# A change to a kernel

A Trainium2 kernel in raw Bass. Each change is traced through the code before it is run; then its result is given, and at the end why.

## The inputs

From the reference program:

~~~python
D_MODEL = 1024
BATCH = 1
SEQ = 256
DEPTH = 2
MIX_WIDTH = D_MODEL
GDN_HEADS = 4
GDN_HEAD_DIM = 128
GDN_WIDTH = GDN_HEADS * GDN_HEAD_DIM
GDN_CONV = 4
GDN_CHUNK = 64
NSA_HEADS = 8
NSA_KV_HEADS = 2
NSA_HEAD_DIM = 64
NSA_WIDTH = NSA_HEADS * NSA_HEAD_DIM
NSA_KV_WIDTH = NSA_KV_HEADS * NSA_HEAD_DIM
CMP_LEN = 32
CMP_STRIDE = 16
CMP_HIDDEN = 2 * NSA_HEAD_DIM
SEL_BLOCK = 64
N_SELECT = 16
WINDOW = 512
Q_BLOCK = 128
ROPE_THETA = 500000.0
ROT_DIM = NSA_HEAD_DIM // 4
D_FF = 2816
N_ADA = 9
NORM_EPS = 1e-6
IN_SIZES = (3 * GDN_WIDTH, GDN_WIDTH, GDN_HEADS, GDN_HEADS,
            NSA_WIDTH, NSA_KV_WIDTH, NSA_KV_WIDTH, NSA_KV_WIDTH,
            NSA_KV_WIDTH, NSA_KV_WIDTH, NSA_KV_WIDTH, 3 * NSA_HEADS)
IN_WIDTH = sum(IN_SIZES)
N_MIXERS = 2
N_META = 16
BLOCK = 128
EPS = 1e-6
NEG_INF = -1e30
FOX_HEADS = 16
FOX_HEAD_DIM = D_MODEL // FOX_HEADS
FOX_IN = 3 * D_MODEL + FOX_HEADS
FOX_FORGET_BIAS = 2.0
HG_HEADS = 8
HG_KEY_DIM = 128
N_GROUPS = 4
TOP_K = 2
def setup_inputs(seed=0):
    out = dict(first_inputs(seed))
    for name, value in second_inputs(seed + 1).items():
        if name != "x":
            out[name + "_2"] = value
    return out
def setup_inputs(seed=0):
    import zlib
    import numpy as np
    out = dict(_drawn_inputs(seed))
    spreads = {}
    factors = {'norm_g': 2.789,
     'gdn_norm_g': 5.031,
     'cmp_pe_k': 4.696,
     'nsa_norm_g': 4.081,
     'fox_norm_2': 3.613,
     'fox_b_f_2': 2.75,
     'fox_q_norm_2': 4.021,
     'fox_k_norm_2': 7.068,
     'hg_norm_2': 3.996,
     'hg_b_f_2': 64.0,
     'hg_lb_logits_2': 2.976,
     'hg_o_norm_2': 14.468,
     'moe_b_grp_2': 23.765,
     'moe_b_rt_2': 16.221,
     'moe_norm_2': 6.003}
    for name, (base, spread) in spreads.items():
        noise = np.random.default_rng([zlib.crc32(name.encode()), seed]).standard_normal(out[name].shape)
        drawn = base * np.exp(spread * noise) if base else spread * noise
        out[name] = jnp.asarray(drawn.astype(out[name].dtype))
    for name, factor in factors.items():
        out[name] = (out[name] * factor).astype(out[name].dtype)
    return out
~~~

## The kernel

This version passes the check below. Parts that the changes do not touch are left out, as marked.

~~~python
from contextlib import ExitStack
import numpy as np
import concourse.bass as bass
from concourse import mybir
P = 128
D = 1024
KC = D // P
T1 = 256
META = 16
T2 = T1 + META
DEPTH = 2
NADA = 9 * D // P
# ... lines 13 to 15 left out
NE = 32
W = 64
SLOTS = 2 * T2
# ... lines 19 to 24 left out
RING = 8
COLS = 256
SLAB = KC * COLS
NEG = -1e30
KT2 = ((0, META), (META, P), (META + P, P))
# ... lines 30 to 39 left out
    at, out = 0, {}
# ... lines 41 to 44 left out
CONST, NCONST = layout([("ident", P), ("ones", P), ("upper", P), ("negrow", T2), ("strict", P), ("blk64", P),
# ... lines 46 to 63 left out
    for at, layer, first in (((0, 0), 0, ADA_PART), ((0, 1), 1, 0), ((1, 0), 1, FFN_SHARE)):
# ... lines 65 to 75 left out
def slab_plan(stages):
    out = []
    for st in stages:
        if st[0] == "ada":
            out += [("ada", st[1], s, "pe") for s in range(st[2], st[3])]
        elif st[0] == "ffn":
            out += [("gate", st[1], st[2], 0, "pe"), ("up", st[1], st[2], 0, "pe")]
            for s in range(FFN_STEPS):
# ... lines 84 to 86 left out
                layer, lo, hi = ada_share(st[1], st[2], s)
# ... lines 88 to 120 left out
def arrivals(plan):
    count, out = [0] * RING, []
    for i in range(len(plan)):
        slot = i % RING - (1 if i and paired(plan, i - 1) else 0)
# ... lines 125 to 217 left out
def slab_array(s, a):
    k = s[0]
    part = lambda w, i, at=0: rows(w[:, at + i * COLS:at + (i + 1) * COLS], KC)
# ... lines 221 to 320 left out
        assert key not in seen, key
# ... lines 322 to 324 left out
def build(nc, ap, stages, marks):
    plan = slab_plan(stages)
    free, arrive = releases(plan), arrivals(plan)
    with ExitStack() as ctx:
        sb = lambda name, shape, dt=F32: ctx.enter_context(nc.sbuf_tensor(name, shape, dt))
        sem = lambda name: ctx.enter_context(nc.semaphore(name))
        def twice(name, shape):
            with nc.sbuf_tensor(name, shape, F32) as plain:
# ... lines 333 to 349 left out
        ps = ctx.enter_context(nc.psum_tensor("ps", [P, 8, 512], F32))
        col = lambda name, i=0, n=1: vec[:, VEC[name][0] + i:VEC[name][0] + i + n]
        cst = lambda name, i=0, n=P: const[:, CONST[name][0] + i:CONST[name][0] + i + n]
        ident, ones, upper = cst("ident"), cst("ones"), cst("upper")
        eps = cst("eps", 0, 1)
        def view(at, *shape, whole=arena):
            n = int(np.prod(shape))
            v = whole[:, at:at + n]
            if len(shape) == 1:
                return v
            names = "abcd"[:len(shape)]
            return v.rearrange(f"p ({' '.join(names)}) -> p {' '.join(names)}", **dict(zip(names, shape)))
# ... lines 362 to 371 left out
        slot_loaded = [sem(f"slot{i}_loaded") for i in range(RING)]
        def slab_here(eng, i):
            slot, value = arrive[i]
            eng.wait_ge(slot_loaded[slot], value)
# ... lines 376 to 409 left out
        def stepper(engine, l=None, path="sparse"):
            eng = {"pe": nc.tensor, "act": nc.scalar, "dve": nc.vector}[engine]
            name = (lambda e: e + "_step") if l is None else (lambda e: f"{path}_{e}{l}")
            def mark(ins, *key):
                marks.put(name(engine), key)
                ins.then_inc(s[name(engine)], 1)
            def await_(other, *key):
                eng.wait_ge(s[name(other)], marks.value(name(other), key))
# ... lines 418 to 420 left out
        bank = lambda i, n=512: ps[:, i, 0:n]
        xs = lambda n: x[:, :, T2 - n:T2]
        QI, QO, ZS, NQK, VC, KC2, VT, SMALL = 0, 3108, 6180, 7204, 8996, 9252, 10276, 10788
        UU, PPP, LO = 0, 1024, 2048
        KCMP, HC, VCMP, CB = SMALL + 264, 11108, 11168, 11296
        VB, KBE, KD, DECT, LL, QE, TT, OT, NW, STATE, VN = (11300, 12324, 13348, 14372, 15396, 16420, 17444, 18468,
# ... lines 427 to 449 left out
        before = lambda q, e: sum(j[4] == e for j in jobs[:job_at[q]])
# ... lines 451 to 489 left out
        RT, GT, GTT, GSEL, GBC = 0, 480, 576, 848, 1392
        MM, OH, POS, PRD, STARTS, CNT, INTS = 1936, 2032, 2224, 2320, 2512, 2544, 2580
        XE, PM, PRQ, ROWS, HTOK, XS, SILE, HTE, HIDE, YSB, GE, GTMP = (2620, 3644, 5276, 5470, 6560, 9632, 14496, 15008,
# ... lines 493 to 497 left out
        POSQ, SLOT, SLQ, GATE = GBC, RT + 392, RT + 398, RT + 404
# ... lines 499 to 508 left out
        part = lambda at, *shape: view(at, *shape, whole=arena_parts)
# ... lines 510 to 544 left out
        def _(pe):
# ... lines 546 to 548 left out
            def slab_in(i):
                slot, at = arrive[i]
                pe.wait_ge(slot_loaded[slot], at if trip[0] is None else trip[0] * (24 // RING * 16) + at)
# ... lines 552 to 596 left out
            def gdn(q, l):
# ... lines 598 to 629 left out
                tri, uu, pp, lo = view(TT, 8, P), view(UU, 8, P), view(PPP, 8, P), view(LO, 8, P)
                for lev in range(LEVELS):
                    for t in range(2):
                        await_("dve", q, "lo", lev, t)
# ... lines 634 to 705 left out
            def nsa_rope(q, l):
                nqk = view(NQK, 7, T1)
                for j in range(7):
                    mm = nc.tensor.matmul(ps[:, 4 + j // 2, j % 2 * T1:j % 2 * T1 + T1], cst("rope"), nqk[:, j],
# ... lines 710 to 721 left out
            def attention(q, st):
# ... lines 723 to 742 left out
                def turn(n):
# ... lines 744 to 749 left out
                    for e in range(2):
                        for c, (k0, kn, _) in enumerate(vv[e]):
# ... lines 752 to 754 left out
                def values(n):
# ... lines 756 to 763 left out
                    for e in range(2):
                        for c, (k0, kn, v) in enumerate(vv[e]):
# ... lines 766 to 777 left out
            def turn_outputs(q, st):
                for i, (at, qn) in enumerate(KT1):
# ... lines 780 to 788 left out
            def fox_sum(q, d):
                await_("act", q, "fsq", d)
                fox_bank7(q, f"s{d}")
                mark(nc.tensor.matmul(bank(7, T2), cst("blk64"), sq[:, d % 8, :], start=True, stop=True), q, "fss", d)
            def fox_turn(q, c):
                await_("dve", q, "o", c // 2 * 6 + 5)
                fox_bank7(q, f"t{c}")
                for i, (at, qn) in enumerate(KT2):
# ... lines 797 to 799 left out
            def fox_logits(q):
                for t, (at, size) in enumerate(KT2):
# ... lines 802 to 805 left out
            def fox_forget(q):
                lf = view(LF, 3, FOXH)
                await_("dve", q, "lf", 2)
                for t, (at, size) in enumerate(KT2):
                    for u in range(t + 1):
                        un = KT2[u][1]
# ... lines 812 to 814 left out
                for t, (at, size) in enumerate(KT2):
                    for u in range(t + 1):
                        un = KT2[u][1]
# ... lines 818 to 820 left out
            def hg_scan(q, st, slab, job):
                sc, kd, kdt, stt = view(HSC, 8, P), view(HKD, 8, P), view(HKDT, 8, P), view(HST, 8, P)
                qeb, hv = view(HQE, 8, P), view(HV, 3, D)
                hq, hk = view(HQ, KC, T2), view(HK, KC, T2)
                for t, (at, n) in enumerate(KT2):
# ... lines 826 to 891 left out
            def token_rows(q, g):
                half, t = divmod(g, 3)
                at, size = KT2[t]
                if g == 5:
                    await_("dve", q, "lg")
                for i in range(4):
                    mm = nc.tensor.transpose(ps[0:size, g, i * P:(i + 1) * P], h[:, 4 * half + i, at:at + size], ident)
                mark(mm, q, "htok", g)
            def sort_tokens(q, l):
                m3 = view(MM, 3, NE)
                await_("dve", q, "m")
                for u in range(3):
                    un = KT2[u][1]
                    mm = nc.tensor.matmul(ps[:, 7, 0:NE], ones[0:un], m3[0:un, u], start=(u == 0), stop=(u == 2))
                mark(mm, q, "count")
                for t in range(3):
                    for u in range(t + 1):
                        un = KT2[u][1]
                        mm = nc.tensor.matmul(ps[:, 6, NE * t:NE * t + NE], (upper if u == t else ones)[0:un], m3[0:un, u],
                                              start=(u == 0), stop=(u == t))
# ... lines 912 to 923 stand in the diff
                        for w, rows_of in enumerate((hi, lo)):
                            mm = nc.tensor.matmul(bank(banks[k % 4], T2), rows_of[0:size, t, k * P:(k + 1) * P],
                                                  pm[0:size, t, half * T2:(half + 1) * T2], start=(t == 0 and w == 0),
                                                  stop=(t == 2 and w == 1))
                    mark_at(mm, q, "xs", half, k)
            def slot_rows(q):
                await_("dve", q, "gates")
                for t, (at, size) in enumerate(KT2):
                    for v, c in enumerate((SLQ, SLQ + 1, GATE, GATE + 1)):
# ... lines 933 to 936 left out
            def sparse_pe(q, l, slab):
                mark2, await2 = stepper("pe", l)
                xe, hte, hide = view(XE, 2, KC, W), view(HTE, 2, 2 * P), view(HIDE, 2, 2, P)
                ysb, ge = view(YSB, 2, 512), view(GE, 2, T2)
                def up_part(e, k):
                    if k == 0:
                        await2("act", "xe", e)
                        if e >= 2:
                            await2("dve", "hte", e - 2)
                    for hh in range(2):
                        slab_here(pe, slab + up_at(e, k, hh))
                    for c in range(4):
                        for hh in range(2):
                            wt = slab_view(slab + up_at(e, k, hh), 4)
                            mm = nc.tensor.matmul(ps[W * hh:W * hh + W, e % 2, :], xe[:, e % 2, 4 * k + c], wt[:, c],
                                                  start=(k == 0 and c == 0), stop=(k == 1 and c == 3))
                    mm.then_inc(s["xu"], 1)
                def turn(e):
                    await2("dve", "hte", e)
                    if e:
                        await2("dve", "hide", e - 1)
                    for j in range(2):
                        mm = nc.tensor.transpose(ps[:, 2, j * P:(j + 1) * P], hte[:, e % 2, j * P:(j + 1) * P], ident)
                    mark2(mm, "turn", e)
                def down_part(e):
                    await2("dve", "hide", e)
                    if e:
                        await2("act", "ysb", e - 1)
                    for hh in range(2):
                        slab_here(pe, slab + down_at(e, hh))
                        wt = slab_view(slab + down_at(e, hh), 2)
                        for j in range(2):
                            for dh in range(2):
                                mm = nc.tensor.matmul(ps[W * dh:W * dh + W, 3, :], hide[:, e % 2, j, W * hh:W * hh + W],
# ... lines 971 to 973 left out
                def combine(e):
                    if e == 0:
                        for k in range(4, KC):
                            await2("act", q, "xs", 1, k)
                    await2("act", "ysb", e)
                    await2("dve", "ge", e)
                    for i in range(4):
                        n = 8 * e + 2 * i
                        if n >= 4:
                            pe.wait_ge(s["moe_x"], MOE_ADDS * l + 2 * (n - 2))
                        for dh in range(2):
                            rows64 = slice(W * dh, W * dh + W)
# ... lines 986 to 993 stand in the diff
                        up_part(e + 1, 0)
# ... lines 995 to 1005 stand in the diff
            def route(q, l, h_at):
                wr = col("wr", l * KC * 36, KC * 36).rearrange("p (k n) -> p k n", k=KC)
                for k in range(KC):
# ... lines 1009 to 1013 left out
                for t, at in enumerate((0, META, META + P)):
# ... lines 1015 to 1019 left out
            def dense_pe(q, l, slab):
                steps = 2 * NE
                mark2, await2 = stepper("pe", l, "dense")
                def up(k):
                    ex, hh = divmod(k, 2)
# ... lines 1025 to 1042 left out
                def down(k):
                    ex, hh = divmod(k, 2)
# ... lines 1045 to 1061 left out
                def step(k):
                    if k + 1 < steps:
                        if (k + 1) % 2 == 0:
# ... lines 1065 to 1072 stand in the diff
                mark2(mm, "gt")
                spread_gates(0)
                up(0)
# ... lines 1076 to 1081 left out
                    trip[0] = None
                for k in range(steps - 8, steps):
                    step(k)
# ... lines 1085 to 1091 stand in the diff
                    dense_pe(q, l, slab)
                with pe.Else():
                    sparse_pe(q, l, slab)
# ... lines 1095 to 1118 left out
            def ada_cols(n, j):
                pe.wait_ge(s["ada_acc"], n + 1)
                pick = cst("sel", 0, 1) if n < ADA_PART else ones[:, 0:1]
# ... lines 1122 to 1125 left out
            def mix_cols(q, st, lo, hi):
                for j in range(lo, hi):
                    ada_cols(ada_before(q) + j, j)
            def share_cols(st, step, n, m):
                _, lo, hi = ada_share(st[1], st[2], step)
                if hi > lo:
                    pe.wait_ge(s["ada_col"], m)
                    for j in range(hi - lo):
                        ada_cols(n + j, j)
                return n + hi - lo, m + (hi > lo)
# ... lines 1136 to 1139 left out
            def up_split(t, i, n, first=False, h_at=None):
                for f in range(2):
# ... lines 1142 to 1144 left out
                    for j in range(2):
                        if f == 0:
                            pe.wait_ge(s["w_lo"], split_at[i + j] + 1)
                        hi, lo = hi_slab(i + j), low_view(i + j)
                        cols = slice(f * P, (f + 1) * P)
                        for k in range(KC):
                            if h_at is not None and f == 0 and j == 0:
                                pe.wait_ge(s["h_lo"], h_at + k + 1)
                            mm = thirds(ps[:, u % 3, j * T1:j * T1 + n], hi[:, k, cols], lo[:, k, cols], hh_hi[:, k],
                                        hh_lo[:, k], k == 0, k == KC - 1)
                    mm.then_inc(s["up_done"], 1)
            def down_split(q, t, i, n, a):
                hi, lo = hi_slab(i, 2), low_view(i, 2)
                pe.wait_ge(s["hid_done"], 2 * t + 2)
                pe.wait_ge(s["w_lo"], split_at[i] + 1)
                for d in range(KC):
                    cols = slice(d * P, (d + 1) * P)
                    for f in range(2):
                        mm = thirds(ps[:, 3 + d // 2, d % 2 * T1:d % 2 * T1 + n], hi[:, f, cols], lo[:, f, cols],
# ... lines 1164 to 1170 left out
            for q, st in enumerate(stages):
# ... lines 1172 to 1191 left out
                if st[0] == "ffn":
# ... lines 1193 to 1195 left out
                    for a in range(FFN_STEPS):
# ... lines 1197 to 1203 left out
                        _, lo, hi = ada_share(st[1], st[2], a)
                        slab += 1 + hi - lo
# ... lines 1206 to 1281 left out
        def _(act):
# ... lines 1283 to 1290 left out
            def split_hi(i):
# ... lines 1292 to 1296 left out
                nc.scalar.copy(hi_slab(i), slab_view(i)).then_inc(s["w_hi"], 1)
# ... lines 1298 to 1300 left out
            def gdn(q, l):
# ... lines 1302 to 1340 left out
                for lev in range(LEVELS):
                    for t in range(2):
# ... lines 1343 to 1345 left out
                        mark(nc.scalar.copy(pp[:, 4 * t:4 * t + 4], ps[:, t, :].rearrange("p (a n) -> p a n", a=4)),
# ... lines 1347 to 1356 left out
                mark(nc.scalar.copy(vn[:, 0:4], four(2)), q, "vn", 0)
                await_("pe", q, "state")
                mark(nc.scalar.copy(st1, four(4)), q, "state")
                await_("pe", q, "o", 0)
                mark(nc.scalar.copy(ot[:, :, 0:P], four(5)), q, "ot", 0)
                await_("pe", q, "vn", 1)
                mark(nc.scalar.copy(vn[:, 4:8], four(3)), q, "vn", 1)
                await_("pe", q, "o", 1)
                mark(nc.scalar.copy(ot[:, :, P:T1], four(6)), q, "ot", 1)
# ... lines 1366 to 1373 left out
            def nsa_blocks(q, l, job):
# ... lines 1375 to 1377 left out
                for c, src in enumerate((nqk[:, 4], view(VC, T1))):
                    for g in range(2):
                        nc.scalar.copy(kc2[0:64, c, g, :], src[64 * g:64 * g + 64, :])
                        ins = nc.scalar.copy(kc2[64:128, c, g, 0:T1 - 1], src[64 * g:64 * g + 64, 1:T1])
                mark(ins, q, "kc2")
            def attention(q, st):
# ... lines 1384 to 1397 left out
                def copy(n):
                    br, i, j = units[n]
                    _, _, vv, tiles, keys = attn_operands(st, br, i, j)
                    qn = tiles[i][1]
                    await_("pe", q, "turn", n)
                    if n >= 2:
                        await_("pe", q, "pv", n - 2)
                    for e in range(2):
                        c = 0
                        if vv[e][0][1] < P:
                            kn = vv[e][0][1]
                            ins = nc.scalar.copy(pt[0:kn, n % 2, e, 0:qn], turn_bank(st, e, 0, qn)[0:kn])
                            c = 1
                        if c < len(vv[e]):
                            m = len(vv[e])
                            ins = nc.scalar.copy(pt[:, n % 2, e, c * P:m * P], turn_bank(st, e, c * P, m * P))
                    mark(ins, q, "pt", n)
                return exp, copy
# ... lines 1416 to 1422 left out
            def take_outputs(q, st):
                for i, (at, qn) in enumerate(KT1):
# ... lines 1425 to 1438 left out
            def value_in(q, job, i):
                idx = stage_jobs(("fox",))[i][1]
                act.wait_ge(s["proj_done"], job + i + 1)
                size = KT2[idx[1]][1]
                nc.scalar.copy(view(FV, 3, D)[0:size, idx[1], idx[0] * COLS:(idx[0] + 1) * COLS],
                               ps[0:size, (job + i) % 2, 0:COLS]).then_inc(s["proj_act"], 1)
            def fox_forget(q):
                a, b = view(LF + 48, 3, FOXH), view(LF + 96, 3, FOXH)
                for t, (at, size) in enumerate(KT2):
                    await_("dve", q, "fabs", t)
                    mark(nc.scalar.activation(b[0:size, t], b[0:size, t], ACT.Exp), q, "fe", t)
                for t, (at, size) in enumerate(KT2):
# ... lines 1451 to 1455 left out
            def fox_output(q, c):
                await_("pe", q, "y_att", c)
                mark(nc.scalar.copy(view(FY, KC, T2)[:, c], bank(7, T2)), q, "y_att", c)
            def hg_act(q, job, st):
# ... lines 1460 to 1463 left out
                def take(i):
# ... lines 1465 to 1471 left out
                    elif kind == "hv":
                        size = KT2[idx[1]][1]
                        ins = nc.scalar.copy(view(HV, 3, D)[0:size, idx[1], idx[0] * COLS:(idx[0] + 1) * COLS],
                                             ps[0:size, (job + i) % 2, 0:COLS])
                    else:
                        ins = nc.scalar.copy(hgt[:, idx], src)
# ... lines 1478 to 1480 left out
                nc.scalar.preload_act_table_set("natural_log_exp_and_others")
# ... lines 1482 to 1486 left out
                for t, (at, n) in enumerate(KT2):
# ... lines 1488 to 1504 left out
                    for k, i in enumerate(range(*hg_jobs[t])):
# ... lines 1506 to 1508 left out
                    if t:
                        await_("pe", q, "hs", t, 5)
                        for c in (0, 64):
                            nc.scalar.copy(sc[c:c + 32, :, c + 32:c + 64],
                                           ps[c:c + 32, 2, 0:256].rearrange("p (h n) -> p h n", h=8))
                        await_("pe", q, "hs", t, 6)
                        nc.scalar.copy(sc[0:64, :, 64:128], ps[0:64, 3, :].rearrange("p (h n) -> p h n", h=8))
                    wide = min(n, 32)
                    await_("dve", q, "hacc", t, min(levels, 5) - 1)
                    for c in range(0, n, wide):
                        ins = nc.scalar.copy(sc[c:c + wide, :, c:c + wide], near[c:c + wide, :, 0:wide])
                    mark(ins, q, "hsum", t)
                    if t < 2:
# ... lines 1522 to 1524 left out
                        for b in range(2):
                            ins = nc.scalar.copy(kdt[0:n, 4 * b:4 * b + 4],
# ... lines 1527 to 1532 left out
                    for b in range(2):
                        ins = nc.scalar.copy(ho[:, 4 * b:4 * b + 4, at:at + n],
                                             ps[:, 6 + b, :].rearrange("p (a n) -> p a n", a=4)[:, :, 0:n])
                    mark(ins, q, "ho", t)
                nc.scalar.preload_act_table_set("natural_log_exp_and_others")
                await_("act", q, "ho", 2)
                for b in range(2):
                    mark(nc.scalar.activation(sq[:, 4 * b:4 * b + 4], ho[:, 4 * b:4 * b + 4], ACT.Square), q, "hosq", b)
                for c in range(KC):
                    await_("pe", q, "hon", c)
# ... lines 1543 to 1551 stand in the diff
                    mark_at(nc.scalar.copy(xs[:, k, half * T2:(half + 1) * T2], bank(banks[k % 4], T2)), q, "xs", half, k)
            def sparse_act(q, l):
                mark2, await2 = stepper("act", l)
                sile, ysb = view(SILE, 2, 2 * P), view(YSB, 2, 512)
                def gather(e):
                    at = act.value_load(expert_at(e), min_val=0, max_val=SLOTS)
                    if e >= 2:
                        act.wait_ge(s["xu"], 2 * NE * l + 2 * (e - 1))
                    mark2(nc.scalar.copy(view(XE, 2, KC, W)[:, e % 2], view(XS, KC, SLOTS + W)[:, :, bass.ds(at, W)]),
                          "xe", e)
                def silu_e(e):
                    act.wait_ge(s["xu"], 2 * NE * l + 2 * e + 2)
                    if e >= 2:
                        await2("dve", "hte", e - 2)
                    mark2(nc.scalar.activation(sile[:, e % 2], ps[:, e % 2, 0:STEP], ACT.Silu), "sile", e)
                def take_y(e):
                    act.wait_ge(s["xd"], 2 * NE * l + 2 * e + 2)
# ... lines 1569 to 1581 stand in the diff
                        silu_e(e + 1)
                    take_y(e)
            def route(q, l):
                await_("pe", q, "lgt")
                mark(nc.scalar.copy(view(GSEL, T2)[0:36], ps[0:36, 4, 0:T2]), q, "lgt")
                hi = part(HTOK, 3, D)
                for g in range(6):
                    half, t = divmod(g, 3)
# ... lines 1590 to 1595 stand in the diff
                mark(nc.scalar.activation(view(PAIR, 3), view(PAIR, 3), ACT.Exp), q, "pair")
            def dense_act(q, l):
                steps = 2 * NE
                mark2, await2 = stepper("act", l, "dense")
                def gates(e):
                    w(f"gb_ps{l}", e + 1, 4)
                    nc.scalar.copy(view(GBC, 2, T2)[:, e % 2], bank(6, T2)).then_inc(s[f"gb_ready{l}"], 1)
# ... lines 1603 to 1616 left out
                await2("pe", "gt")
                mark2(nc.scalar.copy(view(GTT, T2)[0:NE], ps[0:NE, 7, 0:T2]), "gtt")
# ... lines 1619 to 1623 left out
                        step(k)
                    trip[0] = None
                for k in range(steps - 8, steps):
# ... lines 1627 to 1633 stand in the diff
                    dense_act(q, l)
                with act.Else():
                    sparse_act(q, l)
            def norm_root(q, n_norm, n):
                name, value = written[q]
                nc.scalar.preload_act_table_set("natural_log_exp_and_others")
# ... lines 1640 to 1644 left out
                link(nc.scalar.activation(rstd[:, 0:n], bank(norm_bank(stages, q), n), ACT.Ln, scale=1.0 / D, bias=eps))
# ... lines 1646 to 1664 left out
            for q, st in enumerate(stages):
                slab = slab_at[q]
                if st[0] == "ada":
                    norm_root(q + 1, 0, norm_of(stages[q + 1])[0])
                    for a in range(ADA_PART):
# ... lines 1670 to 1672 left out
                        nc.scalar.copy(acc[:, a % 4, :], ps[:, 4 + a % 2, 0:COLS]).then_inc(s["ada_acc"], 1)
# ... lines 1674 to 1681 left out
                if shift:
                    nc.scalar.preload_act_table_set("silu_and_others")
# ... lines 1684 to 1700 left out
                elif st[0] == "mix":
                    job = job_at[q]
                    qi, zs, nqk = view(QI, 12, T1 + 3), view(ZS, 4, T1), view(NQK, 7, T1)
                    def evict(i):
# ... lines 1705 to 1710 left out
                        nc.scalar.copy(dst, bank((job + i) % 4, T1)).then_inc(s["proj_act"], 1)
                    for i in range(14):
                        evict(i)
                    nc.scalar.preload_act_table_set("natural_log_exp_and_others")
# ... lines 1715 to 1718 left out
                    exp, copy = attention(q, st)
# ... lines 1720 to 1722 left out
                    for i in range(2, 8):
                        evict(14 + i)
                        exp(i - 2)
                        copy(i - 2)
                    zc, ec, cb = view(ZC, 2, 2 * NCMP), view(EC, 2, 2 * NCMP), view(CB, 2)
                    for c in range(2):
                        act.wait_ge(s["proj_done"], job + 23 + c)
                        b = (job + 22 + c) % 4
                        mark(nc.scalar.copy(cb[:, c:c + 1], ps[:, b, 64:65]), q, "cb", c)
# ... lines 1732 to 1737 left out
                        copy(6 + c)
                    await_("pe", q, "kcmp")
                    for e in range(2):
                        nc.scalar.copy(view(KCMP, NCMP)[64 * e:64 * e + 64],
                                       ps[0:64, (job + 22) % 4, e * NCMP:(e + 1) * NCMP])
                    await_("pe", q, "vcmp")
                    mark(nc.scalar.copy(view(VCMP, 2 * 64)[0:NCMP], ps[0:NCMP, (job + 23) % 4, 0:2 * 64]), q, "cmp")
                    for i in range(8):
                        evict(24 + i)
                        for n_unit in (8 + 2 * i, 9 + 2 * i):
                            exp(n_unit)
                            copy(n_unit)
# ... lines 1750 to 1752 left out
                elif st[0] == "fox":
                    job = job_at[q]
                    nc.scalar.preload_act_table_set("natural_log_exp_and_others")
# ... lines 1756 to 1765 left out
                    exp, copy = attention(q, st)
                    n_units = len(attn_units(st))
                    exp(0)
                    for n_unit in range(n_units):
                        copy(n_unit)
# ... lines 1771 to 1788 left out
        def _(dve):
# ... lines 1790 to 1834 left out
            def gdn(q, l, job):
# ... lines 1836 to 1911 left out
                tri, uu, lo = view(TT, 8, P), view(UU, 8, P), view(LO, 8, P)
# ... lines 1913 to 1922 left out
                        mark(nc.vector.tensor_tensor(lo[:, s4], dd[:, s4], m4, ALU.mult), q, "lo", lev, t)
# ... lines 1924 to 1978 left out
            def attention(q, st):
# ... lines 1980 to 1984 left out
                def softmax_max(n):
# ... lines 1986 to 1991 left out
                    if keys == NCMP:
                        mask = cst("cneg", i * NCMP, NCMP)[0:qn]
                    elif qn < P:
                        mask = cst("negrow", T2 - P, qn)[0:qn]
                    else:
                        mask = cst("negrow", T2 - keys, keys)[0:qn]
# ... lines 1998 to 2068 left out
            def fox_forget(q):
                lf, a, b = view(LF, 3, FOXH), view(LF + 48, 3, FOXH), view(LF + 96, 3, FOXH)
                for t, (at, size) in enumerate(KT2):
# ... lines 2072 to 2077 left out
                for t, (at, size) in enumerate(KT2):
# ... lines 2079 to 2081 left out
            def fox_rows(q):
                for t, (at, size) in enumerate(KT2):
                    await_("pe", q, "cq", t)
                    mark(nc.vector.tensor_copy(view(CQ, 3, FOXH)[0:size, t], ps[0:size, 4 + t, 0:FOXH]), q, "cqc", t)
            def hg_dve(q, job):
# ... lines 2087 to 2107 left out
                for t, (at, n) in enumerate(KT2):
# ... lines 2109 to 2116 left out
                def masked(t, n, lev):
                    wide = min(n, 32)
                    await_("pe", q, "hs", t, lev)
                    m = cst("near", 32 * (lev + 1), wide)[0:n].rearrange("p (a n) -> p a n", a=1).to_broadcast([n, 8, wide])
# ... lines 2121 to 2126 left out
                    part = hg_tmp[0:n, lev % 2, :, 0:wide]
                    if lev >= 2:
                        await_("dve", q, "hacc", t, lev - 2)
                    elif t:
                        await_("dve", q, "hacc", t - 1, min(KT2[t - 1][1].bit_length() - 1, 5) - 1)
                    mark(nc.vector.tensor_tensor(part, src, m, ALU.mult), q, "hmask", t, lev)
                    await_("dve", q, "hmask", t, lev)
                    mark(nc.vector.tensor_tensor(near[0:n, :, 0:wide], near[0:n, :, 0:wide], part, ALU.add),
                         q, "hacc", t, lev)
                for t, (at, n) in enumerate(KT2):
# ... lines 2137 to 2140 left out
                    def differences(lev):
# ... lines 2142 to 2145 left out
                        elif t:
                            await_("pe", q, "hs", t - 1, KT2[t - 1][1].bit_length() - 2)
                        m = n // (2 * sz)
                        for half in range(2):
                            ref = bv[:, :, :, 0, sz - 1:sz].to_broadcast([P, 8, m, sz])
                            ins = nc.vector.tensor_tensor(ev[:, :, :, half], bv[:, :, :, half], ref, ALU.subtract)
# ... lines 2152 to 2197 left out
                                                    op1=ALU.mult), q, "hon")
                await_("dve", q, "hon")
                mark(nc.vector.tensor_tensor(h[:], ho, hgt, ALU.mult), q, "y_hg")
# ... lines 2201 to 2220 stand in the diff
                pos, posq = view(POS, 3, NE), view(POSQ, 3, NE)
# ... lines 2222 to 2229 stand in the diff
                await_("dve", q, "ends")
                mark(nc.vector.tensor_tensor(starts, starts, cnt, ALU.subtract), q, "starts")
                await_("pe", q, "rank")
# ... lines 2233 to 2236 left out
                mark(nc.vector.scalar_tensor_tensor(out=posq, in0=over3(cst("iota", 0, NE)), scalar=float(W), in1=pos,
# ... lines 2238 to 2242 left out
                mark(nc.vector.tensor_tensor(prq, oh, over2(posq), ALU.mult), q, "prq")
                await_("dve", q, "prd")
                mark(nc.vector.tensor_reduce(view(SLOT, 3, 2), pr, X_AXIS, ALU.add), q, "slot")
# ... lines 2246 to 2253 stand in the diff
                mark(nc.vector.tensor_reduce(view(GSUM, 3), view(GEXP, 3, 4), X_AXIS, ALU.add), q, "gsum")
                await_("act", q, "pair")
                await_("dve", q, "gsum")
                mark(nc.vector.scalar_tensor_tensor(out=view(GDEN, 3), in0=pair, scalar=1.0, in1=view(GSUM, 3),
                                                    op0=ALU.add, op1=ALU.mult), q, "gden")
                await_("dve", q, "gden")
# ... lines 2260 to 2266 stand in the diff
                sile, hte, hide = view(SILE, 2, 2 * P), view(HTE, 2, 2 * P), view(HIDE, 2, 2 * P)
                ge, tmp, rows4 = view(GE, 2, T2), view(GTMP, 2, T2), view(ROWS, 4, T2)
                def hidden_e(e):
                    await2("act", "sile", e)
                    if e >= 2:
                        await2("pe", "turn", e - 2)
                    mark2(nc.vector.tensor_tensor(hte[:, e % 2], ps[:, e % 2, STEP:2 * STEP], sile[:, e % 2], ALU.mult),
                          "hte", e)
                def take_turn(e):
                    await2("pe", "turn", e)
                    if e >= 2:
                        dve.wait_ge(s["xd"], 2 * NE * l + 2 * (e - 1))
                    mark2(nc.vector.tensor_copy(hide[:, e % 2], ps[:, 2, 0:2 * P]), "hide", e)
                def gate_rows(e):
                    if e:
                        await2("dve", "ge", e - 1)
                    for j in range(2):
                        mark2(nc.vector.scalar_tensor_tensor(out=tmp[:, j], in0=rows4[:, j], scalar=cst("slot_id", e, 1),
                                                             in1=rows4[:, 2 + j], op0=ALU.is_equal, op1=ALU.mult),
                              "gtmp", e, j)
                    if e >= 2:
                        await2("pe", "add", e - 2, 3)
                    await2("dve", "gtmp", e, 1)
                    mark2(nc.vector.tensor_tensor(ge[:, e % 2], tmp[:, 0], tmp[:, 1], ALU.add), "ge", e)
                def add(e):
                    for i in range(4):
                        await2("pe", "add", e, i)
# ... lines 2294 to 2299 left out
                await2("pe", "rows")
                mark2(nc.vector.tensor_copy(view(ROWS, 4, T2), ps[:, 4:8, 0:T2]), "rows")
                await2("dve", "rows")
# ... lines 2303 to 2311 left out
            def first_of(q, name, values, top, cand, index, onehot, n):
                wide = lambda v: v.rearrange("p (t a) -> p t a", a=1).to_broadcast([P, 3, n])
                rev = cst("rev", PER_GROUP - n, n).rearrange("p (a n) -> p a n", a=1).to_broadcast([P, 3, n])
                mark(nc.vector.tensor_reduce(top, values, X_AXIS, ALU.max), q, name + "max")
                await_("dve", q, name + "max")
                mark(nc.vector.tensor_tensor(cand, values, wide(top), ALU.is_equal), q, name + "eq")
# ... lines 2318 to 2322 left out
                mark(nc.vector.tensor_tensor(onehot, rev, wide(index), ALU.is_equal), q, name + "oh")
            def route(q, l):
# ... lines 2325 to 2349 left out
                for j, top in enumerate((top1, top2)):
# ... lines 2351 to 2357 left out
            def dense_dve(q, l):
# ... lines 2359 to 2392 left out
                mark2, await2 = stepper("dve", l, "dense")
# ... lines 2394 to 2396 left out
                mark2(nc.vector.tensor_tensor(view(PRD, 3, 2, NE), oh, each, ALU.mult), "og")
                await2("dve", "og")
                mark2(nc.vector.tensor_tensor(view(GT, 3, NE), view(PRD, 3, 2, NE)[:, :, 0], view(PRD, 3, 2, NE)[:, :, 1],
# ... lines 2400 to 2413 left out
            def moe_dve(q, l):
# ... lines 2415 to 2418 left out
                with dve.If(most > W):
# ... lines 2420 to 2433 left out
            def ada_col(l, lo, hi, slabs):
                dve.wait_ge(s["ada_ps"], slabs)
                nc.vector.tensor_tensor(mod[:, l, 2 * lo:2 * hi], ps[:, 7, 300:300 + 2 * (hi - lo)],
                                        col("ada_b", l * NADA + 2 * lo, 2 * (hi - lo)), ALU.add)\
# ... lines 2438 to 2470 left out
            def rope_tables():
# ... lines 2472 to 2476 left out
                lo = float(np.float32(two_pi - hi - mid))
# ... lines 2478 to 2496 left out
            for q, st in enumerate(stages):
# ... lines 2498 to 2514 left out
                if st[0] == "ffn":
# ... lines 2516 to 2525 left out
                    for a in range(FFN_STEPS):
# ... lines 2527 to 2530 left out
                        if a:
                            layer, lo, hi = ada_share(st[1], st[2], a - 1)
# ... lines 2533 to 2535 left out
                        layer, lo, hi = ada_share(st[1], st[2], a)
# ... lines 2537 to 2645 left out
~~~

## The check

Each version is built for the chip and then run in the instruction-level simulator with its race detector on. The run must end, and the outputs must be finite and agree with the reference within bounds. A version can fail by a data race, a semaphore race, a deadlock, NaN or inf, wrong values, a read of memory that it has not written, or a refusal by the build. The simulator fills memory that was never written with NaN and refuses most reads of bytes that still belong to an earlier tile.

## Change 1, to the kernel above

~~~diff
--- before.py
+++ after.py
@@ -912,12 +912,22 @@
                 mark(mm, q, "rank")
                 for g in range(6):
                     await_("act", q, "htok", g)
-            def gather(q, half, mark_at, wait_at, banks):
+            def gather_first(q):
+                pm = part(PM, 3, SLOTS)
+                for t in range(3):
+                    await_("dve", q, "pm0", t)
+                await_("act", q, "plain", 5)
+                for k in range(KC):
+                    for t, (at, size) in enumerate(KT2):
+                        mm = nc.tensor.matmul(ps[:, 2, k * W:k * W + W], view(XS, 3, D)[0:size, t, k * P:(k + 1) * P],
+                                              pm[0:size, t, 0:W].bitcast(F32), start=(t == 0), stop=(t == 2))
+                mark(mm, q, "xs0")
+            def gather(q, half, ks, mark_at, wait_at, banks):
                 hi, lo, pm = part(HTOK, 3, D), part(HTLO, 3, D), part(PM, 3, SLOTS)
                 for t in range(3):
                     wait_at("dve", q, "pm", half, t)
-                for k in range(KC):
-                    wait_at("dve", q, "lo", 2 + 3 * (k // 4))
+                for k in ks:
+                    wait_at("dve", q, "lo", 5)
                     if k >= 4:
                         wait_at("act", q, "xs", half, k - 4)
                     for t, (at, size) in enumerate(KT2):
@@ -986,8 +996,14 @@
                             mm = nc.tensor.matmul(ps[:, 4 + 2 * (i % 2) + dh, 0:T2], ysb[rows64, e % 2, i * P:(i + 1) * P],
                                                   ge[rows64, e % 2], start=True, stop=True)
                         mark2(mm, "add", e, i)
+                ready = lambda engine, *key: (await2 if engine == "act" else await_)(engine, *key)
+                sort = lambda half, ks: gather(q, half, ks, mark2, ready, (4, 5, 6, 7))
                 up_part(0, 0)
+                sort(0, range(4))
                 up_part(0, 1)
+                sort(0, range(4, KC))
+                for k in range(4, KC):
+                    await2("act", q, "xs", 0, k)
                 mark2(slot_rows(q), "rows")
                 for e in range(NE):
                     if e + 1 < NE:
@@ -995,11 +1011,14 @@
                     turn(e)
                     if e == 0:
                         await2("dve", "rows")
-                        gather(q, 1, mark2, lambda engine, *key: (await2 if engine == "act" else await_)(engine, *key),
-                               (4, 5, 6, 7))
+                        sort(1, range(2))
                     if e + 1 < NE:
                         up_part(e + 1, 1)
+                    if e == 0:
+                        sort(1, range(2, 5))
                     down_part(e)
+                    if e == 0:
+                        sort(1, range(5, KC))
                     if e:
                         combine(e - 1)
                 combine(NE - 1)
@@ -1065,8 +1084,7 @@
                             spread_gates((k + 1) // 2)
                         up(k + 1)
                     down(k)
-                for k in range(4, KC):
-                    await_("act", q, "xs", 0, k)
+                await_("dve", q, "lo", 5)
                 await2("dve", "gt")
                 for t, (at, size) in enumerate(KT2):
                     mm = nc.tensor.transpose(ps[0:NE, 7, at:at + size], view(GT, 3, NE)[0:size, t], ident[0:size, 0:size])
@@ -1085,7 +1103,7 @@
             def moe_pe(q, l, slab, h_at):
                 route(q, l, h_at)
                 sort_tokens(q, l)
-                gather(q, 0, mark, await_, (6, 7, 0, 1))
+                gather_first(q)
                 await_("dve", q, "ints")
                 most = pe.value_load(most_at, min_val=0, max_val=T2)
                 with pe.If(most > W):
@@ -1543,9 +1561,9 @@
                     mark(nc.scalar.activation(sq[:, c], bank(c % 4, T2), ACT.Ln, scale=1.0 / P, bias=eps), q, "hon0", c)
                 await_("act", q, "hon0", KC - 1)
                 mark(nc.scalar.activation(sq[:], sq[:], ACT.Exp, scale=-0.5), q, "hon")
-            def take_sorted(q, half, mark_at, wait_at, banks):
+            def take_sorted(q, half, ks, mark_at, wait_at, banks):
                 xs = view(XS, KC, SLOTS + W)
-                for k in range(KC):
+                for k in ks:
                     wait_at("pe", q, "xs", half, k)
                     if half == 1 and k == 0:
                         await_("dve", q, "xpad")
@@ -1569,13 +1587,21 @@
                     if e >= 2:
                         await2("pe", "add", e - 2, 3)
                     mark2(nc.scalar.copy(ysb[:, e % 2], ps[:, 3, :]), "ysb", e)
-                await_("act", q, "xs", 0, KC - 1)
-                gather(0)
+                sort = lambda half, ks: take_sorted(q, half, ks, mark2, await2, (4, 5, 6, 7))
+                await_("pe", q, "xs0")
+                mark2(nc.scalar.copy(view(XE, 2, KC, W)[:, 0], ps[:, 2, :].rearrange("p (k n) -> p k n", k=KC)), "xe", 0)
+                nc.scalar.preload_act_table_set("silu_and_others")
+                sort(0, range(KC))
+                await2("act", q, "xs", 0, KC - 1)
                 gather(1)
                 silu_e(0)
-                take_sorted(q, 1, mark2, await2, (4, 5, 6, 7))
+                sort(1, range(5))
+                silu_e(1)
+                take_y(0)
+                sort(1, range(5, KC))
                 await2("act", q, "xs", 1, KC - 1)
-                for e in range(NE):
+                gather(2)
+                for e in range(1, NE):
                     if e + 2 < NE:
                         gather(e + 2)
                     if e + 1 < NE:
@@ -1590,6 +1616,11 @@
                     size = KT2[t][1]
                     await_("pe", q, "htok", g)
                     mark(nc.scalar.copy(hi[0:size, t, 4 * half * P:4 * (half + 1) * P], ps[0:size, g, :]), q, "htok", g)
+                for g in range(6):
+                    half, t = divmod(g, 3)
+                    size = KT2[t][1]
+                    mark(nc.scalar.copy(view(XS, 3, D)[0:size, t, 4 * half * P:4 * (half + 1) * P], ps[0:size, g, :]),
+                         q, "plain", g)
                 await_("dve", q, "gx")
                 mark(nc.scalar.activation(view(GEXP, 12), view(GEXP, 12), ACT.Exp), q, "gexp")
                 await_("dve", q, "pair")
@@ -1627,7 +1658,6 @@
                     step(k)
             def moe_act(q, l):
                 route(q, l)
-                take_sorted(q, 0, mark, await_, (6, 7, 0, 1))
                 await_("dve", q, "ints")
                 most = act.value_load(most_at, min_val=0, max_val=T2)
                 with act.If(most > W):
@@ -2201,20 +2231,23 @@
             def low_rows(q, g):
                 half, t = divmod(g, 3)
                 size = KT2[t][1]
-                await_("act", q, "htok", g)
+                await_("act", q, "plain", g)
                 cut = slice(4 * half * P, 4 * (half + 1) * P)
                 mark(nc.vector.tensor_tensor(part(HTLO, 3, D)[0:size, t, cut], ps[0:size, g, :],
                                              part(HTOK, 3, D)[0:size, t, cut].bitcast(F32), ALU.subtract), q, "lo", g)
-            def place(q, half):
-                io = cst("iota", half * T2, T2)
+            def place(q, a, b, *key):
+                io = cst("iota", a, b - a)
                 for t, (at, size) in enumerate(KT2):
                     slot = view(SLOT, 3, 2)[0:size, t]
-                    pm = part(PM, 3, SLOTS)[0:size, t, half * T2:(half + 1) * T2]
-                    mark(nc.vector.tensor_scalar(pm, io[0:size], slot[:, 0:1], None, ALU.is_equal), q, "p2", half, t)
-                    await_("dve", q, "p2", half, t)
+                    pm = part(PM, 3, SLOTS)[0:size, t, a:b]
+                    mark(nc.vector.tensor_scalar(pm, io[0:size], slot[:, 0:1], None, ALU.is_equal), q, "p2", a, t)
+                for t, (at, size) in enumerate(KT2):
+                    slot = view(SLOT, 3, 2)[0:size, t]
+                    pm = part(PM, 3, SLOTS)[0:size, t, a:b]
+                    await_("dve", q, "p2", a, t)
                     mark(nc.vector.scalar_tensor_tensor(out=pm, in0=io[0:size], scalar=slot[:, 1:2],
                                                         in1=pm.bitcast(F32),
-                                                        op0=ALU.is_equal, op1=ALU.add), q, "pm", half, t)
+                                                        op0=ALU.is_equal, op1=ALU.add), q, *key, t)
             def sort_tokens(q, l):
                 m3, oh = view(MM, 3, NE), view(OH, 3, 2, NE)
                 starts, cnt, rank = view(STARTS, NE), ps[:, 7, 0:NE], ps[:, 6, 0:3 * NE].rearrange("p (t n) -> p t n", t=3)
@@ -2222,8 +2255,6 @@
                 pr, prq = view(PRD, 3, 2, NE), view(PRQ, 3, 2, NE)
                 over3 = lambda v: v.rearrange("p (a n) -> p a n", a=1).to_broadcast([P, 3, NE])
                 over2 = lambda v: v.rearrange("p t (a n) -> p t a n", a=1).to_broadcast([P, 3, 2, NE])
-                for g in range(3):
-                    low_rows(q, g)
                 await_("pe", q, "count")
                 mark(nc.vector.tensor_tensor_scan(starts, ones[:, 0:NE], cnt, 0.0, ALU.mult, ALU.add), q, "ends")
                 mark(nc.vector.tensor_reduce(view(CNT + NE, 1), cnt, X_AXIS, ALU.max), q, "most")
@@ -2246,8 +2277,9 @@
                 await_("dve", q, "prq")
                 mark(nc.vector.tensor_reduce(view(SLQ, 3, 2), prq, X_AXIS, ALU.add), q, "slots")
                 await_("dve", q, "slot")
-                place(q, 0)
-                for g in range(3, 6):
+                place(q, 0, W, "pm0")
+                place(q, W, T2, "pm", 0)
+                for g in range(6):
                     low_rows(q, g)
                 pair, gate = view(PAIR, 3), view(GATE, 3, 2)
                 await_("act", q, "gexp")
@@ -2260,7 +2292,7 @@
                 mark(nc.vector.reciprocal(gate[:, :, 0], view(GDEN, 3)), q, "gate1")
                 await_("dve", q, "gate1")
                 mark(nc.vector.tensor_tensor(gate[:, :, 1], gate[:, :, 0], pair, ALU.mult), q, "gates")
-                place(q, 1)
+                place(q, T2, SLOTS, "pm", 1)
                 mark(nc.vector.memset(view(XS, KC, SLOTS + W)[:, :, SLOTS:], 0.0), q, "xpad")
             def sparse_dve(q, l):
                 mark2, await2 = stepper("dve", l)
~~~

### Trace

1. The hunks in order.
- PE `gather_first`: new; reads `view(XS, 3, D)` and PM columns 0:64, and writes all 512 columns of bank 2.
- PE `gather`: gains `ks` and always waits for `"lo", 5`.
- `sparse_pe`: half 0 moves inside the branch on banks 4 to 7; half 1 is split 2, 3, 3 around expert 0.
- `dense_pe`: the ACT `xs` waits become `await_("dve", q, "lo", 5)`.
- `moe_pe`: `gather(q, 0, ...)` becomes `gather_first(q)`.
- ACT `take_sorted`: gains `ks`. `sparse_act`: XE buffer 0 comes from bank 2, and the sorting copies interleave with experts 0 and 1.
- ACT `route`: six `"plain"` copies from banks 0 to 5 into `view(XS, 3, D)`. `moe_act` loses its `take_sorted`.
- DVE `low_rows`: waits for `"plain"`. `place`: takes a column range and key. `sort_tokens`: all six `low_rows` now follow both half-0 `place` calls.

2. New buffer. XS starts at 9632 and HTOK at 6560, so HTOK's 3 x 1024 floats end at 9632. `view(XS, 3, D)` covers 9632 to 12704, inside XS, which runs 8 x 608 floats to 14496. Each row range written (`[0:size]`, sizes 16, 128, 128) is the one that the matmul reads. The PE waits for `"plain", 5`, the last of the six copies, so no unwritten byte of it is read.

3. Operands of `gather_first`. The output is `ps[:, 2, k*64:k*64+64]`: eight groups of 64 floats fill 512, one bank. Each k finishes its t = 0, 1, 2 before the next `start=True`. The Trainium skill says that `first_mm` clears bits over the whole bank but leaves data, so finished groups keep their sums. The stationary slice is size x 128, the moving one size x 64, both viewed as F32. Nothing illegal shows there.

4. Who else uses bank 2? `token_rows` writes group g with `nc.tensor.transpose(ps[0:size, g, ...]`, so g = 2 (half 0, t = 2, 128 rows) lives in bank 2. It has three readers:
- ACT `"htok", 2`;
- ACT `"plain", 2`;
- DVE `low_rows(q, 2)`, which reads `ps[0:size, g, :]`.

The two ACT reads close with `await_("act", q, "plain", 5)`. Does `gather_first` wait for the DVE read?

5. Its DVE waits are only `await_("dve", q, "pm0", t)`, t = 0, 1, 2. DVE order in `sort_tokens` is:
- `place(q, 0, W, "pm0")`, 6 instructions;
- `place(q, W, T2, "pm", 0)`, 6 instructions;
- `low_rows` for g = 0, 1, 2, 3, 4, 5.

So `"lo", 2` is marked nine DVE marks after `"pm0", 2`. The value waited for is reached before `low_rows(2)` is issued. `low_rows(2)` itself waits only for `"plain", 2` from ACT, not for the PE.

6. Could the old code have supplied the wait? It had `low_rows` for g = 0, 1, 2 at the head of `sort_tokens`, and `gather` waited for `"lo"` 2 or 5 before its matmuls. The new `gather` waits for `"lo", 5`, but `gather_first` precedes it. In `moe_pe` the order is `route`, `sort_tokens`, `gather_first`, then `"ints"`. `sort_tokens` on the PE waits for ACT `"htok"` at its end, and its printed DVE wait is `"m"`, long before `lo`. Wherever `"ints"` is marked, it is awaited only after `gather_first` has been issued.

7. Hence the PE writes bank 2 with the first sorted columns while the DVE still has six `place` instructions and `low_rows(0)`, `low_rows(1)` ahead of its read of the same bank, all 512 columns, partitions 0 to 127. Neither order is enforced. The Trainium skill states that a TensorE write and a VectorE read of one bank and quadrant must be kept apart by a semaphore, and that the chip does not arbitrate. If the PE goes first, the low part of token group 2 is also computed from overwritten data.

8. A neighbour: `up_part(0, 0)` writes bank 0 (`e % 2`) in `sparse_pe`, before `sort(0, range(4))` has waited for `"lo", 5`. Its waits are `"xe", 0`, which follows `"xs0"`, plus weights. `low_rows(0)` reads bank 0. Whether `"ints"` comes after `lo` is in omitted lines, so this one stays open.

9. The pad: DVE `memset(view(XS, KC, SLOTS + W)[:, :, SLOTS:], 0.0)` touches floats 9632 + 608k + 544 onward. For k = 0 that is 10176 to 10240, inside the plain tokens. It follows ACT's `"plain", 5` through `low_rows(5)`. Yet no printed DVE wait covers `"xs0"`, so the `gather_first` reads of those columns are unordered against it: a second race, with more distance in time.

10. ACT overwriting plain tokens with sorted half 0: `sort(0, range(KC))` follows `await_("pe", q, "xs0")`, marked on the last matmul. The Trainium skill says that matmuls complete in program order, so that reuse is closed.

11. Deadlock. PE half 0, k = 4 waits for ACT `xs 0 0`, which ACT makes after `xe 0`. `turn(0)` needs `sile 0`, which comes after ACT's half 0. PE `sort(1, range(2, 5))` at k = 4 needs ACT `xs 1 0`, issued right after `silu_e(0)`. ACT `silu_e(1)` needs `xu` = 4, given by `up_part(1, 1)`; `take_y(0)` follows `down_part(0)`, and the last three sorts follow on both sides. No cycle appears.

12. Windows: on the sparse path no expert exceeds 64 tokens, so `gather(1)` starts at most at 64 and ends by 128, within half 0's 272. `gather(2)` comes after half 1. No fault.

13. Weighing: the bank 2 conflict needs no omitted line, occurs on both paths since `gather_first` precedes the branch, and no semaphore orders it in either direction. The pad race is second. Wrong values could follow, but the race detector should report the unordered access first. The forecast is a data race on PSUM bank 2 between `gather_first` and `low_rows(q, 2)`.

Verdict before the run: it fails with a data race (chance of passing: 4 in 100).

### Result

The version failed with a data race.

~~~text
PsumBankConflict: PSUM bank conflict (core 0): DVE READ(ps) and the earlier PE WRITE(ps) both use PSUM bank 2, partitions 0-31, and nothing orders them: the earlier instruction is PE instruction #8964 and engine DVE is only synchronized with PE instructions through #8958.
Prior Instruction I-11442 :  PE Matmult out=[dt.float32@ps_set+1088:[[4096, 128], [1, 64]]] in=[dt.float32@arena_parts_set+4732:[[21640, 128], [1, 64]], dt.float32@arena_set+11808:[[21640, 128], [1, 128]]] start_tensor_calc=False stop_tensor_calc=True tile_size=(128, 128) tile_position=(0, 0) 
Current Instruction I-28499 : DVE TensorTensor wait:S[act_step]>=341 out=[dt.float32r@arena_parts_set+20192:[[21640, 128], [1, 512]]] in=[dt.float32@ps_set+1024:[[4096, 128], [1, 512]], dt.float32@arena_parts_set+8608:[[21640, 128], [1, 512]]] op=AluOpType.subtract  update:S[dve_step]++1
~~~

## Trying a fix

Step 7 found it: PE #8964 (I-11442) is `gather_first`'s last matmul in bank 2; DVE I-28499 is `low_rows(q, 2)`. A repair needs a bank whose readers precede `"pm0"`: bank 7. Steps 8 and 9 name two neighbours, `up_part(0, 0)` and the pad, each needing a wait.

~~~diff
--- before.py
+++ after.py
@@ -920,5 +920,5 @@
                 for k in range(KC):
                     for t, (at, size) in enumerate(KT2):
-                        mm = nc.tensor.matmul(ps[:, 2, k * W:k * W + W], view(XS, 3, D)[0:size, t, k * P:(k + 1) * P],
+                        mm = nc.tensor.matmul(ps[:, 7, k * W:k * W + W], view(XS, 3, D)[0:size, t, k * P:(k + 1) * P],
                                               pm[0:size, t, 0:W].bitcast(F32), start=(t == 0), stop=(t == 2))
                 mark(mm, q, "xs0")
@@ -999,4 +999,5 @@
                 ready = lambda engine, *key: (await2 if engine == "act" else await_)(engine, *key)
                 sort = lambda half, ks: gather(q, half, ks, mark2, ready, (4, 5, 6, 7))
+                await_("dve", q, "lo", 0)
                 up_part(0, 0)
                 sort(0, range(4))
@@ -1590,5 +1591,5 @@
                 sort = lambda half, ks: take_sorted(q, half, ks, mark2, await2, (4, 5, 6, 7))
                 await_("pe", q, "xs0")
-                mark2(nc.scalar.copy(view(XE, 2, KC, W)[:, 0], ps[:, 2, :].rearrange("p (k n) -> p k n", k=KC)), "xe", 0)
+                mark2(nc.scalar.copy(view(XE, 2, KC, W)[:, 0], ps[:, 7, :].rearrange("p (k n) -> p k n", k=KC)), "xe", 0)
                 nc.scalar.preload_act_table_set("silu_and_others")
                 sort(0, range(KC))
@@ -2294,4 +2295,5 @@
                 mark(nc.vector.tensor_tensor(gate[:, :, 1], gate[:, :, 0], pair, ALU.mult), q, "gates")
                 place(q, T2, SLOTS, "pm", 1)
+                await_("pe", q, "xs0")
                 mark(nc.vector.memset(view(XS, KC, SLOTS + W)[:, :, SLOTS:], 0.0), q, "xpad")
             def sparse_dve(q, l):
~~~

Token groups occupy banks 0 to 5; the printed DVE reads of bank 7's counts precede `"pm0"`. The sparse sort rewrites bank 7 only after `up_part(0, 0)` has awaited ACT `"xe", 0`. The new waits order bank 0 and the pad. Neither closes a cycle, since `gather_first` needs only `"pm0"` and `"plain"`, and `low_rows` only ACT. The remaining risk is an earlier reader of XS or an omitted user of bank 7. Chance of passing: 82 in 100.

The patched version passed the check.

The run confirms the move to bank 7 with both waits; no hunk was run alone, and the patched version was not run on a chip. It cures the fault. Output offset 1088 = 1024 + 64 is k = 1, t = 2, not "`gather_first`'s last matmul". Another bank was not needed: by the printed code a wait for `"lo", 2` before the matmuls of `gather_first` would also order bank 2, though it was not run. That `up_part(0, 0)` needs a wait guesses at left-out lines.

## Why change 1 failed

The deciding rule, from the message and the Trainium skill's PSUM page, is that two engines on one bank and quadrant must be ordered. Before the change, half 0 went to banks (6, 7, 0, 1), and each of its matmuls followed a wait for `"lo"` 2 or 5, so the token groups in banks 0 and 1 had been read.

A chip would be harmed: overlap raises a collision, and a PE write that lands first spoils the low parts.

The trace in hindsight. Steps 4 to 7 decided it, and they hold. Recounted, `"lo", 2` does come nine DVE marks after `"pm0", 2`: six from `place`, three from `low_rows`.

The message names one fault, so it does not show step 9's second race. Its numbers hold (stride 544 + 64 = 608; 10176 to 10240 for k = 0), and no printed DVE wait covers `"xs0"`. The patched version adds `await_("pe", q, "xs0")` before the memset, which orders the pad after the reads of `gather_first`.

Step 8 rested on left-out lines about `"ints"`, and the results do not settle it. The patched version adds `await_("dve", q, "lo", 0)` before `up_part(0, 0)`, which orders bank 0 whatever those lines hold. That wait alone was not run.

To carry over. When a change puts a new matmul output in a PSUM bank that other engines read, list every reader of the old contents and check that the matmul is ordered, directly or through another engine, after each one's read. A wait for an earlier mark of the reader's engine does not do that.
